# A change to a kernel

A Trainium2 kernel in raw Bass for eight cores. Each change is traced through the code before it is run; then its result is given, and at the end why.

## The inputs

From the reference program:

~~~python
D_MODEL = 1024
BATCH = 8
SEQ = 2048
DEPTH = 2
DEC_BATCH = 128
DEC_SEQ = 8
PAST_LEN = 16384
PAGE_SIZE = 128
MIX = D_MODEL
W_A = MIX // 4
W_B = MIX // 4
W_C = MIX // 4
W_D = MIX - W_A - W_B - W_C
K_A = 3
H_B = 4
DV = W_B // H_B
DK = DV // 2
GATE_RANK = 16
GATE_TAU = 16.0
GLA_CHUNK = 16
K_C = 31
H_D = 4
D_CHUNK = 128
D_FF = 4 * D_MODEL
ALPHA = (2 * DEPTH) ** 0.25
BETA = (8 * DEPTH) ** -0.25
LN_EPS = 1e-5
SEG = (3 * W_A, H_B * DK, H_B * DK, W_B, W_B, GATE_RANK, 2 * W_C, 2 * W_D)
IN_COLS = int(sum(SEG))
SPLIT_AT = tuple(int(s) for s in np.cumsum(SEG)[:-1])
kernel_name = 'hymba_style_conv_gla_conformer_gmlp_step'
def setup_inputs(seed: int = 0) -> dict:
    key = jax.random.key(seed)
    ks = jax.random.split(key, 32)
    def nrm(k, shape, s):
        return jax.random.normal(k, shape, jnp.float32) * s
    return {
        'x_prompt': nrm(ks[0], (BATCH, SEQ, D_MODEL), 1.0),
        'x_sample': nrm(ks[1], (DEC_BATCH, DEC_SEQ, D_MODEL), 1.0),
        'state_conv_a': nrm(ks[2], (DEPTH, DEC_BATCH, K_A - 1, W_A), 1.0),
        'state_gla': nrm(ks[3], (DEPTH, DEC_BATCH, H_B, DK, DV), 0.5),
        'state_conv_c': nrm(ks[4], (DEPTH, DEC_BATCH, K_C - 1, W_C), 0.5),
        'w_in': nrm(ks[5], (DEPTH, D_MODEL, IN_COLS), D_MODEL ** -0.5),
        'a_conv_w': nrm(ks[6], (DEPTH, K_A, W_A), K_A ** -0.5),
        'b_gate_w2': nrm(ks[7], (DEPTH, GATE_RANK, H_B * DK), GATE_RANK ** -0.5),
        'b_gate_b': nrm(ks[8], (DEPTH, H_B * DK), 0.01),
        'b_norm_g': 1.0 + nrm(ks[9], (DEPTH, W_B), 0.01),
        'c_conv_w': nrm(ks[10], (DEPTH, K_C, W_C), K_C ** -0.5),
        'c_conv_b': nrm(ks[11], (DEPTH, W_C), 0.01),
        'c_ln_g': 1.0 + nrm(ks[12], (DEPTH, W_C), 0.01),
        'c_ln_b': nrm(ks[13], (DEPTH, W_C), 0.01),
        'd_ln_g': 1.0 + nrm(ks[14], (DEPTH, W_D), 0.01),
        'd_ln_b': nrm(ks[15], (DEPTH, W_D), 0.01),
        'd_ws': nrm(ks[16], (DEPTH, H_D, D_CHUNK, D_CHUNK), D_CHUNK ** -0.5),
        'd_bs': 1.0 + nrm(ks[17], (DEPTH, H_D, D_CHUNK), 0.01),
        'w_out': nrm(ks[18], (DEPTH, MIX, D_MODEL), BETA * MIX ** -0.5),
        'ln1_g': 1.0 + nrm(ks[19], (DEPTH, D_MODEL), 0.01),
        'ln1_b': nrm(ks[20], (DEPTH, D_MODEL), 0.01),
        'w_ff1': nrm(ks[21], (DEPTH, D_MODEL, D_FF), D_MODEL ** -0.5),
        'w_ff2': nrm(ks[22], (DEPTH, D_FF, D_MODEL), BETA * D_FF ** -0.5),
        'ln2_g': 1.0 + nrm(ks[23], (DEPTH, D_MODEL), 0.01),
        'ln2_b': nrm(ks[24], (DEPTH, D_MODEL), 0.01),
    }
~~~

## The kernel

This version passes the check below. Parts that the changes do not touch are left out, as marked.

~~~python
import os
import numpy as np
import ml_dtypes
from contextlib import ExitStack
import concourse.bass as bass
import concourse.mybir as mybir
from concourse.bass_utils import run_bass_kernel_spmd
F32 = mybir.dt.float32
BF16 = mybir.dt.bfloat16
ALU = mybir.AluOpType
AF = mybir.ActivationFunctionType
AX = mybir.AxisListType
# ... lines 13 to 19 stand in the diff
SMP = 2
MSTART = -0.1
FSTART = 0.0
# ... lines 23 to 29 stand in the diff
def I(name, *a, **k):
    return lambda e: getattr(e, name)(*a, **k)
class Op:
    __slots__ = ("eng", "fns", "reads", "writes", "deps", "signal", "cnt", "dkey", "didx", "cost",
                 "lat", "nbytes", "key", "tab", "seq", "left", "succ", "ready", "order", "edges", "beg", "fin", "alt", "held", "adj")
    def __init__(self, eng, fns, reads, writes, dkey, cost, lat, nbytes, tab):
        self.eng = eng
        self.fns = fns
# ... lines 38 to 43 left out
        self.dkey = dkey
# ... lines 45 to 58 left out
class Prog:
# ... lines 60 to 69 left out
    def add(self, eng, fns, reads=(), writes=(), dkey=None, cost=100.0, lat=60.0, nbytes=0, tab=None):
# ... lines 71 to 74 left out
        if not isinstance(fns, list):
            fns = [fns]
# ... lines 77 to 104 left out
    def pe(self, mms, reads=(), writes=()):
        cost = sum(c for _, c in mms)
        return self.add("pe", [f for f, _ in mms], reads, writes, cost=cost, lat=200.0)
    def act(self, fn, reads=(), writes=(), n=512, tab=None):
        return self.add("act", fn, reads, writes, cost=190.0 + 0.833 * n, lat=60.0, tab=TABLES.get(tab))
    def dve(self, fn, reads=(), writes=(), n=512, rate=1.1):
        return self.add("dve", fn, reads, writes, cost=140.0 + rate * n, lat=60.0)
    def either(self, afn, vfn, reads=(), writes=(), n=512, rate=1.1):
        op = self.act(afn, reads, writes, n)
        op.alt = ("dve", [vfn], 140.0 + rate * n)
        return op
    def pool(self, fn, reads=(), writes=(), n=64):
        return self.add("pool", fn, reads, writes, cost=800.0 + 2.3 * n, lat=60.0)
    def dma(self, q, out, in_, reads=(), writes=(), dkey=None, nbytes=65536, **kw):
        cost = 1300.0 if q == "pool" else 70.0
        return self.add(q, I("dma_start", out=out, in_=in_, **kw), reads, writes, dkey=(q, dkey), cost=cost,
                        lat=3000.0, nbytes=nbytes)
# ... lines 122 to 274 left out
    def emit(self, block):
        emap = {"pe": "tensor", "act": "scalar", "dve": "vector", "pool": "gpsimd", "sp": "sync"}
        prog = self
        def mk(ename):
            def body(eng):
                waited = {}
                for op in prog.ops[ename]:
                    need = {}
                    for d in op.edges:
                        if d.dkey is not None:
                            s = prog.dsem[d.dkey]
                            v = 16 * d.didx
                            k = ("d", d.dkey)
                        else:
                            s = prog.esem[d.eng]
                            v = d.cnt
                            k = ("e", d.eng)
                        if need.get(k, (None, 0))[1] < v:
                            need[k] = (s, v)
                    for k, (s, v) in need.items():
                        if waited.get(k, 0) >= v:
                            continue
                        eng.wait_ge(s, v)
                        waited[k] = v
                    for f in op.fns:
                        ins = f(eng)
                    if op.dkey is not None:
                        ins.then_inc(prog.dsem[op.dkey], 16)
                    elif op.signal:
                        ins.then_inc(prog.esem[ename], 1)
                if ename == "sp":
                    for k, lst in prog.dkeys.items():
                        v = 16 * len(lst)
                        if waited.get(("d", k), 0) < v:
                            eng.wait_ge(prog.dsem[k], v)
            return body
# ... lines 311 to 323 left out
    def k(self, lo=0, hi=None):
        if hi is None:
            hi = self.n
        b0 = self.boff + lo * self.esz
        b1 = self.boff + hi * self.esz
        return [(self.ns, g) for g in range(b0 // GR, (b1 - 1) // GR + 1)]
    def ap(self, off, dims, parts=128, p0=0):
        return bass.AP(self.t, p0 * self.pstride + self.off + off, [[self.pstride, parts]] + [list(d) for d in dims])
    def c(self, c0, n, parts=128, p0=0):
        return self.ap(c0, [[1, n]], parts, p0)
    def sub(self, lo, n):
        return Buf(self.t, self.pstride, self.off + lo, n, self.esz, self.ns, self.boff + lo * self.esz)
def mm(out, lhsT, rhs, n, start, stop, fp32=False, **kw):
    c = max(n, 56) / 2.4 + 2.5
    return (I("matmul", out, lhsT, rhs, start=start, stop=stop, **kw), c * 4 if fp32 else c)
# ... lines 339 to 341 left out
def build_program():
    nc = bass.Bass("TRN2", target_bir_lowering=False)
    def din(name, shape, dt=F32):
        return nc.dram_tensor(name, shape, dt, kind="ExternalInput")
    def dout(name, shape):
        return nc.dram_tensor(name, shape, F32, kind="ExternalOutput")
    def dint(name, shape, dt):
        return nc.dram_tensor(name, shape, dt, kind="Internal")
# ... lines 350 to 359 left out
    gw2_d = din("gw2", [2, 16, 128])
# ... lines 361 to 384 left out
    def DAP(t, off, dims):
        return bass.AP(t, off, [list(d) for d in dims])
    st = ExitStack()
    with st:
        P = Prog(nc)
        def mk(name, n, dt):
            t = st.enter_context(nc.sbuf_tensor("s_" + name, [128, n], dt))
            esz = 4 if dt == F32 else 2
            return Buf(t, n, 0, n, esz, name, 0)
        NTX = 640
        xbMs = [mk("xbM%d" % i, 8 * (512, NTX)[i == SMP % 2], BF16) for i in range(2)]
        xbF = mk("xbF", 8 * NTX, BF16)
        ymixs = [mk("ymix%d" % i, 8 * (512, NTX)[i == SMP % 2], BF16) for i in range(2)]
        hbuf = mk("hbuf", 8 * NTX, BF16)
        accr = [mk("acc%d" % i, 1024, F32) for i in range(6)]
        fring = [mk("fr%d" % i, 4096, BF16) for i in range(3)]
        mring = [mk("mr%d" % i, WCOLS, BF16) for i in range(2)]
        lngs = [mk("lng%d" % i, 2048, F32) for i in range(2)]
# ... lines 403 to 409 stand in the diff
        trilb = mk("trilb", 128, BF16)
        sblkb = mk("sblkb", 128, BF16)
        hm4 = mk("hm4", 4, F32)
        bmk = mk("bmk", 256, BF16)
        rmask = mk("rmask", 256, BF16)
        tokm = mk("tokm", 16, F32)
        cvec = mk("cvec", 2 * NCV, F32)
        ngb = mk("ngb", 2, F32)
        gw2 = mk("gw2", 128, F32)
        dlng = mk("dlng", 2 * 256, F32)
# ... lines 420 to 428 stand in the diff
        scr_t = st.enter_context(nc.sbuf_tensor("scr", [128, SCRB // 2], BF16))
        scr_h = {BF16: scr_t, F32: scr_t.bitcast(F32)}
        class Arena:
# ... lines 432 to 436 left out
            def carve(self, n, dt):
                esz = 4 if dt == F32 else 2
                b0 = (self.top + 63) // 64 * 64
                self.top = b0 + n * esz
                assert self.top <= self.size, ("scratch overflow", self.top)
                return Buf(self.hs[dt], self.size // esz, b0 // esz, n, esz, self.ns, b0)
# ... lines 443 to 449 left out
            def c(self, c0, n, parts=128, p0=0):
                return self.f.c(c0, n, parts, p0)
            def ap(self, off, dims, parts=128, p0=0):
                return self.f.ap(off, dims, parts, p0)
            def k(self, *a):
                return self.key
        banks = [Bank(i) for i in range(8)]
        ctr = {"M": 0, "F": 0, "ev": 0}
        def mbank():
            ctr["M"] += 1
            return banks[ctr["M"] % 4]
# ... lines 461 to 463 left out
        def evac(out_ap, in_ap, reads, writes, n, eng=None):
            P.either(I("activation", out_ap, in_ap, AF.Copy), I("tensor_copy", out_ap, in_ap), reads, writes, n)
        MT = [[(1024, 1552)], [(512, 1024)], [(0, 512)], [(1552, 2064)], [(2064, 2576)]]
        def w_src(l, ti):
            if ti < 5:
                parts, o = [], 0
# ... lines 470 to 485 left out
        def w_load(kind, S, l, ti):
# ... lines 487 to 497 left out
            parts, n = w_src(l, ti)
# ... lines 499 to 517 left out
        def w_next(ti, gate):
            parts, n = w_src(1, ti)
# ... lines 520 to 525 left out
        def cload(buf, src, q="sp", parts=128, dims=None):
            P.dma(q, buf.ap(0, dims if dims else [[1, buf.n]], parts=parts), src, [], buf.k(), dkey=("c", buf.ns))
# ... lines 528 to 530 left out
        for c in range(4):
            P.dma("sp", accr[c].c(0, 1024), DAP(xp_d, c * 128 * 1024, [[1024, 128], [1, 1024]]), [], accr[c].k(),
                  dkey=("acc", c), nbytes=1 << 19)
        def consts():
            cload(cvec, DAP(cvec_d, 0, [[NCV, 128], [128 * NCV, 2], [1, NCV]]), dims=[[NCV, 2], [1, NCV]])
            cload(rmask, rmask_d.ap())
            cload(hm4, hm4_d.ap())
            for l in range(2):
                P.dve(I("tensor_scalar", ngb.c(l, 1), cvec.c(l * NCV + 6, 1), -1.0, None, ALU.mult),
                      cvec.k(), ngb.k(), 1)
            cload(bmk, bm_d.ap(), "pool")
            cload(trilb, tril_d.ap(), "pool")
# ... lines 543 to 551 stand in the diff
            cload(dlng, DAP(dln_d, l * 512, [[0, 128], [1, 512]]))
            cload(dbias, DAP(dbt_d, l * 4 * 128 * 128, [[128, 128], [128 * 128, 4], [1, 128]]), dims=[[128, 4], [1, 128]])
            wst = lngs[1].sub(0, 1024) if l == 0 else Arena(27 * 1024).carve(8 * 128, F32)
            P.dma("sp", wst.ap(0, [[128, 8], [1, 128]]), DAP(dwst_d, l * 8 * 128 * 128, [[128, 128], [128 * 128, 8], [1, 128]]),
# ... lines 556 to 558 left out
        def rsqrt_small(out_ap, var_ap, tmp, n, reads, writes):
            P.dve(I("tensor_scalar", tmp.c(0, n), var_ap, 1.0, EPS, ALU.mult, ALU.add), reads, tmp.k(0, n), n)
# ... lines 561 to 569 left out
        def emit_M(S, l):
            has_s = S == SMP
            last = S == NSB - 1
            xb_i = mcnt[0] % 2
            xbM = xbMs[xb_i]
            ymix = ymixs[xb_i]
            XS = xbM.n // 8
            mcnt[0] += 1
            nP = 512
            NT = nP + (128 if has_s else 0)
            NCH = NT // 128
            TT = [(0, 512, "p")] + ([(512, 128, "s")] if has_s else [])
            cv = lambda col: cvec.c(l * NCV + col, 1)
            def chs(t0, n):
                return range(t0 // 128, (t0 + n) // 128)
            def kx(t0, n):
                return [("xbM", xb_i, c) for c in chs(t0, n)]
            def ky(part, t0, n):
                return [("ym", xb_i, part, c) for c in chs(t0, n)]
            def mm_fm(wb, nco, cc0, ccn, t0, n, pb, k2=()):
                P.pe([mm(pb.c(0, n, parts=ccn), wb.ap(kc * nco + cc0, [[1, ccn]]), xbM.c(kc * XS + t0, n), n,
                         kc == 0, kc == 7) for kc in range(8)], wb.k() + kx(t0, n) + list(k2), pb.k())
# ... lines 592 to 594 left out
            def cview(buf, j, L, H, t0, n, kind, shift=0):
                if kind == "p":
                    return buf.ap(j * L + t0 + shift, [[1, n]])
                return buf.ap(j * L + H + nP + shift, [[H + 8, 16], [1, 8]])
            def kcv(buf, j, L, H, t0, n, kind, lo, hi):
                if kind == "p":
                    return buf.k(j * L + t0 + lo, j * L + t0 + n + hi)
                return buf.k(j * L + H + nP, j * L + H + nP + 16 * (H + 8))
            def tview(buf, base, n, kind):
                if kind == "p":
                    return buf.ap(base, [[1, n]])
                return buf.ap(base, [[8, 16], [1, 8]])
# ... lines 607 to 613 left out
            for c in range(NCH):
                if l == 0 and S == 0:
                    s_ = hbuf.sub(1024 * c, 1024)
                    P.act(I("activation", s_.c(0, 512), acc_of(S, l, c).c(0, 512), AF.Copy), acc_of(S, l, c).k(), s_.k(0, 512), 512)
                    P.dve(I("tensor_copy", s_.c(512, 512), acc_of(S, l, c).c(512, 512)), acc_of(S, l, c).k(), s_.k(512, 1024), 512)
                    sk = s_.k()
                else:
                    s_ = ymix.sub(c * 1024, 1024)
                    sk = sorted({("ym", xb_i, e // XS, e % XS // 128) for e in range(c * 1024, c * 1024 + 1024, 128)})
                    P.dma("sp", s_.c(0, 1024), DAP((xb0_d, xb1_d)[l], gid(S, c) * 128 * 1024, [[1024, 128], [1, 1024]]),
                          [("xb0", S, c // 4)] if l == 0 else [("xb1", gid(S, c))], sk, dkey=("xin", c), nbytes=1 << 18)
                pb = mbank()
                P.pe([tr(pb.b.c(fc * 128, 128), s_.c(fc * 128, 128), identb.c(0, 128), 128) for fc in range(8)],
# ... lines 627 to 633 stand in the diff
            keT = arB.carve(NT, BF16)
            gsb = arB.carve(2 * NT, BF16)
            vtm = arB.carve(NCH * 256, BF16)
            ketm = arB.carve(NCH * 128, BF16)
            elast = arB.carve(32, F32)
# ... lines 639 to 642 left out
            zlr = arB.carve(NT, F32)
# ... lines 644 to 649 left out
            Sbdb = arB.carve(4 * 256, BF16)
            arT = Arena(mT)
            mQ = arB.top
            sq_ = [arB.carve(512, F32) for _ in range(2)]
            arQ = Arena(mQ)
# ... lines 655 to 665 stand in the diff
                      pb.k() + ngb.k(), kt, n, AF.Exp)
                P.act(I("activation", B3.c(t0, n), B3.c(t0, n), AF.Ln, bias=1.0, scale=1.0), kt, kt, n, AF.Ln)
                for c in chs(t0, n):
                    P.dve(I("tensor_tensor_scan", B4.c(c * 128, 128), rmask.c(0 if c < 4 else 128, 128), B3.c(c * 128, 128), 0.0,
                            ALU.mult, ALU.add), rmask.k() + B3.k(c * 128, c * 128 + 128), B4.k(c * 128, c * 128 + 128), 128, 2.1)
                P.act(I("activation", B3.c(t0, n), B4.c(t0, n), AF.Exp, scale=-1.0 / 16.0), k4, kt, n, AF.Exp)
                P.act(I("activation", B4.c(t0, n), B4.c(t0, n), AF.Exp, scale=1.0 / 16.0), k4, k4, n, AF.Exp)
                if kind == "p":
                    P.dve(I("tensor_copy", elast.ap(0, [[1, 4]]), B3.ap(127, [[128, 4]])), kt, elast.k(), 4)
                else:
                    P.dve(I("tensor_copy", elast.ap(8, [[1, 16]]), B3.ap(512 + 7, [[8, 16]])), kt, elast.k(), 16)
            pairs = [(0, 2), (2, 2)] + ([(4, 1)] if has_s else [])
# ... lines 678 to 689 left out
            ar = Arena(16 * 1024 if has_s else 20 * 1024 + 512)
# ... lines 691 to 752 left out
            if has_s or last:
# ... lines 754 to 761 left out
                if has_s:
                    P.dma("sp", DAP(nas_d, l * 32 * 256, [[256, 32], [1, 256]]), stg_a.c(0, 256, parts=32), stg_a.k(), [], dkey="nas")
                else:
                    P.dma("sp", DAP(nap_d, l * 512, [[256, 2], [1, 256]]), stg_a.c(0, 256, parts=2), stg_a.k(), [], dkey="nap")
            for h in range(4):
                P.either(I("activation", keTm.c(h * NT, NT), keT.c(0, NT), AF.Copy, scale=hm4.c(h, 1)),
                         I("tensor_scalar", keTm.c(h * NT, NT), keT.c(0, NT), hm4.c(h, 1), None, ALU.mult),
                         keT.k() + hm4.k(), keTm.k(h * NT, h * NT + NT), NT, 0.4)
            for (t0, n, kind) in TT:
                pb = mbank()
                c0 = t0 // 128
# ... lines 773 to 779 stand in the diff
                     keTm.k() + qeT.k(c * 128, c * 128 + 128), pa.k())
                mk_ = trilb if kind == "p" else sblkb
                t_, a_ = ta_[0], attm[c % 2]
                evac(t_.c(0, 512), pa.c(0, 512), pa.k(), t_.k(), 512)
# ... lines 784 to 786 left out
            def intra(po, o, c, a_):
                return [mm(po.c(o + h * 64, 64), a_.c(h * 128, 128), vtm.c(c * 256 + h * 64, 64), 64, False, h == 3,
                           skip_group_check=True) for h in range(4)]
            def finish(po, c, m, pi):
# ... lines 791 to 793 left out
                P.dve(I("tensor_reduce", ss.c(s0, m * 4), sq.ap(0, [[64, m * 4], [1, 64]]), AX.X, ALU.add),
                      sq.k(0, m * 256), ss.k(), m * 256)
                P.dve(I("tensor_scalar", ss.c(s0, m * 4), ss.c(s0, m * 4), 1.0 / 64.0, EPS, ALU.mult, ALU.add), ss.k(), ss.k(), 8)
# ... lines 797 to 799 left out
                pt = mbank()
                P.pe([tr(pt.b.c((j * m + i) * 128, 128), on.c(i * 256 + j * 128, 128), identb.c(0, 128), 128)
                      for j in range(2) for i in range(m)], on.k(0, m * 256) + identb.k(), pt.k())
                for j in range(2):
                    P.dve(I("scalar_tensor_tensor", ymix.c((2 + j) * XS + c * 128, m * 128), pt.b.c(j * m * 128, m * 128),
# ... lines 805 to 811 stand in the diff
                pd = mbank()
                P.pe([mm(pd.c(0, 256), ketm.c(c * 128, 128), vtm.c(c * 256, 256), 256, True, True)],
                     ketm.k(c * 128, c * 128 + 128) + vtm.k(c * 256, c * 256 + 256), pd.k())
# ... lines 815 to 824 stand in the diff
                P.pe([mm(po.c(o, 256), qeT.c(c * 128, 128), Sbdb.c(c * 256, 256), 256, True, False, skip_group_check=True)]
                     + intra(po, o, c, a_),
                     qeT.k(c * 128, c * 128 + 128) + Sbdb.k(c * 256, c * 256 + 256) + a_.k() + vtm.k(c * 256, c * 256 + 256), po.k())
                if o:
                    finish(po, c - 1, 2, c // 2)
# ... lines 830 to 836 stand in the diff
                S0b = [arT.carve(4 * 256, BF16) for _ in range(2)]
                ketms = [arQ.carve(4 * 128, BF16) for _ in range(2)]
                qeTs = [arQ.carve(4 * 128, BF16) for _ in range(2)]
                reds = arB.carve(2 * 64, F32)
                P.dma("sp", S0c.ap(0, [[64, 16], [1, 64]]), DAP(stg_d, l * 16 * 8192, [[64, 128], [8192, 16], [1, 64]]),
                      [], S0c.k(), dkey="stg", nbytes=1 << 20)
                a_ = scores(c, "s")
                po = mbank()
# ... lines 845 to 855 left out
                for rd in range(8):
# ... lines 857 to 864 left out
                    for h in range(4):
                        P.dve(I("tensor_tensor", reds.ap(0, [[64, 2], [1, 64]], parts=32, p0=32 * h),
                                pd.ap(64 * h, [[256, 2], [1, 64]], parts=32, p0=32 * h),
                                S0c.ap(rd * 128, [[64, 2], [1, 64]], parts=32, p0=32 * h), ALU.add),
                              pd.k() + kr, reds.k(), 128)
                    P.dve(I("tensor_tensor", S0c.ap(rd * 128, [[64, 2], [1, 64]]), reds.ap(0, [[64, 2], [1, 64]]),
                            elast.ap(8 + rd * 2, [[1, 2], [0, 64]]), ALU.mult), reds.k() + elast.k(), kr, 128)
                P.dma("sp", DAP(ngs_d, l * 16 * 8192, [[64, 128], [8192, 16], [1, 64]]), S0c.ap(0, [[64, 16], [1, 64]]),
                      S0c.k(), [], dkey="ngs", nbytes=5 << 20)
# ... lines 874 to 890 stand in the diff
                cv32 = ar.carve(2 * 512, F32)
# ... lines 892 to 904 stand in the diff
                          [], stc_st.k(), dkey="stc", nbytes=480 * 1024)
                    for grp in range(4):
                        for j in range(2):
# ... lines 908 to 915 stand in the diff
                for (t0, n, kind) in TT:
                    for j in range(2):
                        pb = mbank()
                        mm_fm(w4, nco4, j * 128, 128, t0, n, pb)
                        if l == 0 and S < NSB - 1 and j == 0 and kind == "p":
# ... lines 921 to 924 left out
                            P.dma("pool", DAP(xb0_d, (S + 1) * 512 * 1024, [[1024, 512], [1, 1024]]),
                                  DAP(xp_d, (S + 1) * 512 * 1024, [[1024, 512], [1, 1024]]), [g], [("xb0", S + 1, 0)],
                                  dkey=("xb0", S), nbytes=5 << 19)
                            if S + 1 == SMP:
                                P.dma("pool", DAP(xb0_d, 2048 * 1024, [[1024, 128], [1, 1024]]), xs_d.ap(), [g],
                                      [("xb0", S + 1, 1)], dkey=("xb0s", S), nbytes=5 << 17)
                        P.either(I("activation", ca32.c(j * NT + t0, n), pb.c(0, n), AF.Copy, scale=0.5),
                                 I("tensor_scalar", ca32.c(j * NT + t0, n), pb.c(0, n), 0.5, None, ALU.mult), pb.k(),
                                 ca32.k(j * NT + t0, j * NT + t0 + n), n)
                    for j in range(2):
                        pb = mbank()
                        mm_fm(w4, nco4, 256 + j * 128, 128, t0, n, pb)
# ... lines 937 to 944 stand in the diff
                        if kind == "s":
# ... lines 946 to 990 stand in the diff
                        pb = mbank()
                        P.pe([tr(pb.c(0, 128, parts=30), cst.c(j * 158, 30), ident32.c(0, 128), 128, True)], cst.k() + ident32.k(), pb.k())
                        evac(stg_c.c(j * 128, 128, parts=30), pb.c(0, 128, parts=30), pb.k(), stg_c.k(j * 128, j * 128 + 128), 128)
                    P.dma("sp", DAP(ncp_d, l * 30 * 256, [[256, 30], [1, 256]]), stg_c.c(0, 256, parts=30), stg_c.k(), [], dkey="ncp")
                if has_s:
                    for j in range(2):
                        pb = mbank()
                        P.pe([tr(pb.c(0, 128), cst.c(j * 158 + 30, 128), ident32.c(0, 128), 128, True)], cst.k() + ident32.k(), pb.k())
                        evac(stg_c2.c(j * 128, 128), pb.c(0, 128), pb.k(), stg_c2.k(j * 128, j * 128 + 128), 128)
                    for q in range(16):
                        P.dma("sp", DAP(ncs_d, l * 480 * 256 + q * 30 * 256 + 22 * 256, [[256, 8], [1, 256]]),
                              stg_c2.c(0, 256, parts=8, p0=8 * q), stg_c2.k(), [], dkey=("ncs", q))
            def mixer_d():
# ... lines 1004 to 1006 left out
                ar = Arena(16 * 1024 if has_s else 20 * 1024 + 512)
                if S == 0 and l == 0:
                    ar = Arena(0, xbF, "xbFa")
# ... lines 1010 to 1066 left out
        def load_acc(S, l, c):
            if l == 0:
                src = xs_d.ap() if c == 4 else DAP(xp_d, (S * 512 + c * 128) * 1024, [[1024, 128], [1, 1024]])
                rk = []
            else:
                src = DAP(x2_d, gid(S, c) * 128 * 1024, [[1024, 128], [1, 1024]])
# ... lines 1073 to 1076 left out
        def emit_F(S, l, win):
            has_s = S == SMP
            y_i = fcnt[0] % 2
            ymix = ymixs[y_i]
            fcnt[0] += 1
            NT = 512 + (128 if has_s else 0)
            NCH = NT // 128
            TT = [(0, 512)] + ([(512, 128)] if has_s else [])
            TH = [(0, 256), (256, 256)] + ([(512, 128)] if has_s else [])
            def chs(t0, n):
                return range(t0 // 128, (t0 + n) // 128)
            def lnload(which):
                if S == 0:
                    P.dma("sp", lngs[which].c(0, 2048), DAP(lnv_d, (l * 4 + 2 * which) * 1024, [[0, 128], [1, 2048]]), [],
# ... lines 1091 to 1098 stand in the diff
                a = acc_of(S, l, c)
                P.dve(I("tensor_scalar", f.c(12, 1), f.c(0, 1), f.c(1, 1), 1.0 / 1024.0, ALU.add, ALU.mult), f.k(), f.k(), 1)
                P.dve(I("tensor_scalar", f.c(13, 1), f.c(12, 1), f.c(12, 1), EPS, ALU.mult, ALU.subtract), f.k(), f.k(), 1)
                P.dve(I("tensor_scalar", f.c(15, 1), f.c(2, 1), f.c(3, 1), 1.0 / 1024.0, ALU.add, ALU.mult), f.k(), f.k(), 1)
                P.dve(I("tensor_tensor", f.c(13, 1), f.c(15, 1), f.c(13, 1), ALU.subtract), f.k(), f.k(), 1)
                P.pool(I("tensor_tensor", f.c(14, 1), f.c(13, 1), cNH.c(0, 1), ALU.pow), f.k() + cNH.k(), f.k(), 1)
                P.dve(I("scalar_tensor_tensor", a.c(0, 1024), a.c(0, 1024), f.c(12, 1), lng.c(0, 1024), ALU.subtract, ALU.mult),
                      a.k() + f.k() + lng.k(), a.k(), 1024)
                P.dve(I("scalar_tensor_tensor", a.c(0, 1024), a.c(0, 1024), f.c(14, 1), lng.c(1024, 1024), ALU.mult, ALU.add),
# ... lines 1108 to 1128 left out
            for c in range(NCH):
                for ch in range(2):
# ... lines 1131 to 1134 left out
                    P.dve(I("scalar_tensor_tensor", a.c(0, 512), a.c(0, 512), ALPHA, pb.c(0, 512), ALU.mult, ALU.add,
                            accum_out=fst.c(c * 16 + ch, 1)), a.k() + pb.k(), a.k() + fst.k(c * 16, c * 16 + 16), 600)
# ... lines 1137 to 1139 left out
            for half in range(4):
# ... lines 1141 to 1159 left out
                for ch in range(2):
                    w2 = w_load("F", S, l, 7 + half * 4 + 2 + ch)[0]
                    for c in range(NCH):
# ... lines 1163 to 1176 left out
                        else:
                            P.dve(I("scalar_tensor_tensor", a.c(0, 512), a.c(0, 512), 1.0, pb.c(0, 512), ALU.mult, ALU.add,
                                    accum_out=fst.c(c * 16 + ch, 1)), a.k() + pb.k(), a.k() + fst.k(c * 16, c * 16 + 16), 600)
                            sq(c, ch, pb)
                            if ch == 1:
                                ln(c, 1, l == 1)
                                if l == 1:
                                    dst = ys_d.ap() if c == 4 else DAP(yp_d, (S * 512 + c * 128) * 1024, [[1024, 128], [1, 1024]])
# ... lines 1185 to 1191 left out
        for i, (S, l) in enumerate(order):
# ... lines 1193 to 1202 left out
def _consts():
# ... lines 1204 to 1213 left out
    c["tokm"] = (p[:, None] // 8 == np.arange(16)[None, :]).astype(np.float32)
    return c
def _cvec(inp, l):
    def fm(v, nchunk):
        return np.asarray(v, np.float32).reshape(nchunk, 128).T
    cols = []
    aw = np.asarray(inp["a_conv_w"][l], np.float32)
    for j in range(2):
        for k in range(3):
            cols.append(aw[k, j * 128:(j + 1) * 128][:, None])
# ... lines 1224 to 1235 stand in the diff
def _dbt(inp):
    bs = np.asarray(inp["d_bs"], np.float32)
    out = np.zeros((2, 2, 2, 128, 128), np.float32)
    for l in range(2):
        for j in range(2):
            for gg in range(2):
                out[l, 0, j, 64 * gg:64 * gg + 64, :] = bs[l, 2 * j + gg][None, :]
                out[l, 1, j, 64 * gg:64 * gg + 64, :] = np.tile(bs[l, 2 * j + gg, :8], 16)[None, :]
    return np.ascontiguousarray(out.reshape(8, 128, 128))
def _dwst(inp):
    ws = np.asarray(inp["d_ws"], np.float32)
# ... lines 1247 to 1275 left out
def kernel(**inp):
    inp = {k: np.asarray(v) for k, v in inp.items()}
# ... lines 1278 to 1293 left out
    return tuple(np.ascontiguousarray(o, dtype=np.float32) for o in outs)
~~~

## The check

Each version is built for the chip and then run in the instruction-level simulator with its race detector on. The run must end, and the outputs must be finite and agree with the reference within bounds. A version can fail by a data race, a semaphore race, a deadlock, NaN or inf, wrong values, a read of memory that it has not written, or a refusal by the build. The simulator fills memory that was never written with NaN and refuses most reads of bytes that still belong to an earlier tile.

## Change 1, to the kernel above

~~~diff
--- before.py
+++ after.py
@@ -13,7 +13,7 @@
 DEPTH = 2
 ALPHA = float((2 * DEPTH) ** 0.25)
 EPS = 1e-5
-NCV = 77
+NCV = 149
 GR = 64
 ENGS = ("pe", "act", "dve", "pool", "sp")
 NSB = 4
@@ -23,7 +23,7 @@
 FLAST = -0.2
 NBIG = 12
 NCB = 2
-NSR = 3
+NSR = 2
 WCOLS = 4224
 LEAD = {"sp": 45000.0, "pool": 60000.0}
 TABLES = {AF.Exp: {6}, AF.Ln: {6}, AF.Silu: {18}, AF.Tanh: {11, 18}, AF.Gelu_apprx_tanh: {11}}
@@ -403,7 +403,8 @@
         castbs = [mk("castb%d" % i, 1024, BF16) for i in range(NCB)]
         sring = [mk("sring%d" % i, 512, F32) for i in range(NSR)]
         diagA = mk("diagA", 6 * 128, BF16)
-        diagC = mk("diagC", 62 * 128, BF16)
+        diagC = mk("diagC", 64 * 128, BF16)
+        ident2 = mk("ident2", 64, F32)
         ident32 = mk("ident32", 128, F32)
         identb = mk("identb", 128, BF16)
         onesb = mk("onesb", 128, BF16)
@@ -420,9 +421,10 @@
         dbias = mk("dbias", 2 * 2 * 128, F32)
         wsT = mk("wsT", 2 * 4 * 128, BF16)
         stA = mk("stA", 2 * 2 * 2, BF16)
-        stC = mk("stC", 2 * 2 * 30, BF16)
-        Sbd32 = mk("Sbd32", 2 * 256, F32)
+        stC = mk("stC", 2 * 4 * 15, BF16)
+        Sbd32 = mk("Sbd32", 256, F32)
         cNH = mk("cNH", 8, F32)
+        junk = mk("junk", 512, BF16)
         cEPS = mk("cEPS", 1, F32)
         fst = mk("fst", 5 * 16, F32)
         SCRB = 31 * 1024 + 768
@@ -543,9 +545,11 @@
             cload(sblkb, sblk_d.ap(), "pool")
             cload(tokm, tokm_d.ap())
         P.dve(I("memset", cNH.c(0, 8), -0.5), (), cNH.k(), 8)
+        P.dve(I("memset", gw2.c(0, 128), 0.0), (), gw2.k() + [("gwz", 0)], 128)
         P.dve(I("memset", cEPS.c(0, 1), EPS), (), cEPS.k(), 1)
-        P.dve(I("memset", onesb.c(0, 128), 1.0), (), onesb.k(), 128)
-        P.dve(I("memset", Sbd32.c(0, 512), 0.0), (), Sbd32.k(), 512)
+        P.dve([I("memset", onesb.c(0, 128), 0.0), I("memset", onesb.c(0, 64, 64), 1.0), I("memset", onesb.c(64, 64, 64, 64), 1.0)],
+              (), onesb.k(), 400)
+        P.dve(I("tensor_tensor", ident2.c(0, 64), ident32.c(0, 64), ident32.c(64, 64), ALU.add), ident32.k(), ident2.k(), 64)
         P.dve(I("memset", stA.c(0, 8), 0.0), (), stA.k(), 8)
         P.dve(I("memset", stC.c(0, 120), 0.0), (), stC.k(), 120)
         def d_consts(l):
@@ -627,7 +631,9 @@
                      sk + identb.k(), pb.k())
                 evac(xbM.ap(c * 128, [[XS, 8], [1, 128]]), pb.b.ap(0, [[128, 8], [1, 128]]), pb.k(), [("xbM", xb_i, c)], 1024)
             if S == 0:
-                cload(gw2, DAP(gw2_d, l * 16 * 128, [[128, 16], [1, 128]]), parts=16)
+                for q in range(4):
+                    P.dma("sp", gw2.c(0, 128, parts=16, p0=32 * q + 16), DAP(gw2_d, l * 16 * 128, [[128, 16], [1, 128]]),
+                          [("gwz", 0)], gw2.k() if q == 0 else [("gw2q", q)], dkey=("gw2", q))
             w0, nco0, k20 = w_load("M", S, l, 0)
             arB = Arena(0)
             qeT = arB.carve(NT, BF16)
@@ -655,11 +661,12 @@
             on_ = [arB.carve(512, BF16) for _ in range(2)]
             for (t0, n, kind) in TT:
                 pb = mbank()
-                mm_fm(w0, nco0, 512, 16, t0, n, pb, k20)
-                evac(zlr.c(t0, n, parts=16), pb.c(0, n, parts=16), pb.k(), zlr.k(t0, t0 + n), n)
+                P.pe([mm(pb.c(0, n, parts=32, p0=32 * (kc % 4)), w0.ap(kc * nco0 + 496, [[1, 32]]), xbM.c(kc * XS + t0, n), n,
+                         kc < 4, kc >= 4) for kc in range(8)], w0.k() + kx(t0, n) + list(k20), pb.k())
+                evac(zlr.c(t0, n), pb.c(0, n), pb.k(), zlr.k(t0, t0 + n), n)
                 pb = mbank()
-                P.pe([mm(pb.c(0, n), gw2.c(0, 128, parts=16), zlr.c(t0, n, parts=16), n, True, True, True)],
-                     gw2.k() + zlr.k(t0, t0 + n), pb.k())
+                P.pe([mm(pb.c(0, n), gw2.c(0, 128), zlr.c(t0, n), n, True, True, True)],
+                     gw2.k() + [("gw2q", q) for q in range(1, 4)] + zlr.k(t0, t0 + n), pb.k())
                 kt = B3.k(t0, t0 + n)
                 k4 = B4.k(t0, t0 + n)
                 P.act(I("activation", B3.c(t0, n), pb.c(0, n), AF.Exp, bias=ngb.c(l, 1), scale=-1.0),
@@ -773,7 +780,9 @@
                 P.pe([tr(pb.b.c((c - c0) * 128, 128), keT.c(c * 128, 128), identb.c(0, 128), 128) for c in chs(t0, n)],
                      keT.k(t0, t0 + n) + identb.k(), pb.k())
                 evac(ketm.c(c0 * 128, n), pb.b.c(0, n), pb.k(), ketm.k(c0 * 128, c0 * 128 + n), n)
-            P.dve(I("tensor_copy", Sbdb.c(0, 256), Sbd32.c(l * 256, 256)), Sbd32.k(l * 256, l * 256 + 256), Sbdb.k(0, 256), 256)
+            if S == 0:
+                P.dve(I("memset", Sbd32.c(0, 256), 0.0), (), Sbd32.k(), 256)
+            P.dve(I("tensor_copy", Sbdb.c(0, 256), Sbd32.c(0, 256)), Sbd32.k(), Sbdb.k(0, 256), 256)
             def scores(c, kind):
                 pa = mbank()
                 P.pe([mm(pa.c(h * 128, 128), keTm.c(h * NT + c * 128, 128), qeT.c(c * 128, 128), 128, True, True) for h in range(4)],
@@ -805,7 +814,7 @@
                             cv(7 + j), gsb.c(j * NT + c * 128, m * 128), ALU.mult, ALU.mult),
                           pt.k() + cvec.k() + gsb.k(j * NT + c * 128, j * NT + (c + m) * 128),
                           ky(2 + j, c * 128, m * 128), m * 128)
-            kS = Sbd32.k(l * 256, l * 256 + 256)
+            kS = Sbd32.k()
             po = None
             for c in range(4):
                 a_ = scores(c, "p")
@@ -815,10 +824,10 @@
                 t1 = t1_[c % 2]
                 P.dve(I("scalar_tensor_tensor", t1.c(0, 256), pd.c(0, 256), elast.c(c, 1), bmk.c(0, 256),
                         ALU.mult, ALU.mult), pd.k() + elast.k() + bmk.k(), t1.k(), 256)
-                P.dve(I("scalar_tensor_tensor", Sbd32.c(l * 256, 256), Sbd32.c(l * 256, 256), elast.c(c, 1), t1.c(0, 256),
+                P.dve(I("scalar_tensor_tensor", Sbd32.c(0, 256), Sbd32.c(0, 256), elast.c(c, 1), t1.c(0, 256),
                         ALU.mult, ALU.add), kS + elast.k() + t1.k(), kS, 256)
                 if c < 3:
-                    evac(Sbdb.c((c + 1) * 256, 256), Sbd32.c(l * 256, 256), kS, Sbdb.k((c + 1) * 256, (c + 2) * 256), 256)
+                    evac(Sbdb.c((c + 1) * 256, 256), Sbd32.c(0, 256), kS, Sbdb.k((c + 1) * 256, (c + 2) * 256), 256)
                 o = (c % 2) * 256
                 if o == 0:
                     po = mbank()
@@ -830,7 +839,7 @@
             if last:
                 for h in range(4):
                     P.dma("sp", DAP(ngp_d, l * 8192 + h * 2048, [[64, 32], [1, 64]]),
-                          Sbd32.c(l * 256 + h * 64, 64, parts=32, p0=32 * h), kS, [], dkey="ngp")
+                          Sbd32.c(h * 64, 64, parts=32, p0=32 * h), kS, [], dkey="ngp")
             if has_s:
                 c = 4
                 S0c = arB.carve(16 * 64, F32)
@@ -874,17 +883,18 @@
             def mixer_c():
                 w4, nco4, _ = w_load("M", S, l, 3)
                 if S == 0:
-                    for j in range(2):
-                        for (k0, k1) in ((0, 8), (8, 16), (16, 24), (24, 31)):
-                            P.dve(I("tensor_tensor", diagC.ap((j * 31 + k0) * 128, [[128, k1 - k0], [1, 128]]),
-                                    ident32.ap(0, [[0, k1 - k0], [1, 128]]),
-                                    cvec.ap(l * NCV + 9 + j * 31 + k0, [[1, k1 - k0], [0, 128]]), ALU.mult),
-                                  ident32.k() + cvec.k(), diagC.k((j * 31 + k0) * 128, (j * 31 + k1) * 128), (k1 - k0) * 128)
-                LC = 30 + nP + (16 * 38 if has_s else 0)
+                    for g in range(4):
+                        for q in range(2):
+                            P.dve(I("tensor_tensor", diagC.ap(g * 2048 + q * 64, [[128, 16], [1, 64]]),
+                                    ident2.ap(0, [[0, 16], [1, 64]]),
+                                    cvec.ap(l * NCV + 9 + g * 32 + q * 16, [[1, 16], [0, 64]]), ALU.mult),
+                                  ident2.k() + cvec.k(), diagC.k(g * 2048, g * 2048 + 2048), 1024)
+                LC = 15 + nP // 2 + (16 * 19 if has_s else 0)
+                HS = 15 + nP // 2
                 first = S == 0 and l == 0
                 ar = Arena(14 * 1024 if first else 0)
                 ca32 = ar.carve(2 * NT, F32)
-                gCb = ar.carve(2 * LC, BF16)
+                gP = ar.carve(4 * LC, BF16)
                 cst = ar.carve(2 * 158, F32)
                 if not first:
                     sgt2 = [ar.carve(512, F32) for _ in range(2)]
@@ -892,13 +902,15 @@
                 cb16 = ar.carve(2 * 512, BF16)
                 csq = ar.carve(2 * 512, BF16)
                 ar2 = Arena(0, hbuf, "hbuf") if first else ar
-                mean = ar2.carve(512, F32)
-                msq = ar2.carve(512, F32)
-                rstd = ar2.carve(512, F32)
+                mean = ar2.carve(256, F32)
+                msq = ar2.carve(256, F32)
+                rstd = ar2.carve(256, F32)
                 if first:
                     sgt2 = [ar2.carve(512, F32) for _ in range(2)]
-                for j in range(2):
-                    P.dve(I("tensor_copy", gCb.c(j * LC, 30), stC.c((l * 2 + j) * 30, 30)), stC.k(), gCb.k(j * LC, j * LC + 30), 30)
+                for g in range(4):
+                    P.dve(I("tensor_copy", gP.c(g * LC, 15), stC.c((l * 4 + g) * 15, 15)), stC.k(), gP.k(g * LC, g * LC + 15), 15)
+                def kgs(g):
+                    return gP.k(g * LC + HS, g * LC + LC)
                 if has_s:
                     stc_st = cv32
                     P.dma("sp", stc_st.ap(0, [[256, 4], [1, 256]], parts=120), DAP(stc_d, l * 480 * 256, [[256, 120], [120 * 256, 4], [1, 256]]),
@@ -908,8 +920,11 @@
                             pb = mbank()
                             P.pe([tr(pb.c(0, 120), stc_st.ap(grp * 256 + j * 128, [[1, 128]], parts=120), ident32.ap(0, [[1, 120]], parts=120), 120, True)],
                                  stc_st.k(grp * 256, grp * 256 + 256) + ident32.k(), pb.k())
-                            evac(gCb.ap(j * LC + 30 + nP + grp * 4 * 38, [[38, 4], [1, 30]]), pb.ap(0, [[30, 4], [1, 30]]), pb.k(),
-                                 gCb.k(j * LC + 30 + nP, j * LC + 30 + nP + 16 * 38), 120)
+                            for hf in range(2):
+                                for s in range(2):
+                                    g = 2 * j + hf
+                                    evac(gP.ap(g * LC + HS + grp * 4 * 19, [[19, 4], [1, 15]], parts=64, p0=64 * s),
+                                         pb.ap(s, [[30, 4], [2, 15]], parts=64, p0=64 * hf), pb.k(), kgs(g), 60)
                     P.dma("sp", DAP(ncs_d, l * 480 * 256, [[30 * 256, 16], [1, 22 * 256]]),
                           DAP(stc_d, l * 480 * 256 + 8 * 256, [[30 * 256, 16], [1, 22 * 256]]), [], [], dkey="ncs0")
                     stg_c2 = ar.carve(256, F32)
@@ -937,8 +952,20 @@
                         sgt = sgt2[j]
                         P.act(I("activation", sgt.c(0, n), pb.c(0, n), AF.Tanh, scale=0.5), pb.k(), sgt.k(), n, AF.Tanh)
                         kca = ca32.k(j * NT + t0, j * NT + t0 + n)
-                        P.dve(I("scalar_tensor_tensor", cview(gCb, j, LC, 30, t0, n, kind, shift=30), tview(sgt, 0, n, kind), 1.0,
-                                tview(ca32, j * NT + t0, n, kind), ALU.add, ALU.mult), sgt.k() + kca, kcv(gCb, j, LC, 30, t0, n, kind, 30, 30), n)
+                        for hf in range(2):
+                            g = 2 * j + hf
+                            for s in range(2):
+                                if kind == "p":
+                                    o = gP.ap(g * LC + 15, [[1, n // 2]], parts=64, p0=64 * s)
+                                    a = sgt.ap(s, [[2, n // 2]], parts=64, p0=64 * hf)
+                                    b = ca32.ap(j * NT + t0 + s, [[2, n // 2]], parts=64, p0=64 * hf)
+                                    kg = gP.k(g * LC + 15, g * LC + HS)
+                                else:
+                                    o = gP.ap(g * LC + HS + 15, [[19, 16], [1, 4]], parts=64, p0=64 * s)
+                                    a = sgt.ap(s, [[8, 16], [2, 4]], parts=64, p0=64 * hf)
+                                    b = ca32.ap(j * NT + t0 + s, [[8, 16], [2, 4]], parts=64, p0=64 * hf)
+                                    kg = kgs(g)
+                                P.dve(I("scalar_tensor_tensor", o, a, 1.0, b, ALU.add, ALU.mult), sgt.k() + kca, kg, n // 2)
                         if kind == "p" and last:
                             P.dve(I("scalar_tensor_tensor", cst.c(j * 158, 30), sgt.c(482, 30), 1.0, ca32.c(j * NT + 482, 30), ALU.add, ALU.mult),
                                   sgt.k() + kca, cst.k(), 30)
@@ -946,45 +973,68 @@
                             P.dve(I("scalar_tensor_tensor", cst.c(j * 158 + 30, 128), sgt.c(0, 128), 1.0, ca32.c(j * NT + t0, 128), ALU.add, ALU.mult),
                                   sgt.k() + kca, cst.k(), 128)
                 if not last:
-                    for j in range(2):
-                        P.dve(I("tensor_copy", stC.c((l * 2 + j) * 30, 30), gCb.c(j * LC + nP, 30)),
-                              gCb.k(j * LC + nP, j * LC + nP + 30), stC.k(), 30)
+                    for g in range(4):
+                        P.dve(I("tensor_copy", stC.c((l * 4 + g) * 15, 15), gP.c(g * LC + nP // 2, 15)),
+                              gP.k(g * LC + nP // 2, g * LC + HS), stC.k(), 15)
                 for (t0, n, kind) in TT:
+                    h = n // 2
                     for j in range(2):
                         pb = mbank()
-                        P.pe([mm(tview(pb.f, 0, n, kind), diagC.c((j * 31 + k) * 128, 128), cview(gCb, j, LC, 30, t0, n, kind, shift=k),
-                                 n, k == 0, k == 30) for k in range(31)],
-                             diagC.k(j * 31 * 128, (j + 1) * 31 * 128) + kcv(gCb, j, LC, 30, t0, n, kind, 0, 30), pb.k())
-                        P.either(I("activation", cv32.c(j * 512, n), pb.c(0, n), AF.Identity, bias=cv(71 + j), scale=1.0),
-                                 I("tensor_scalar", cv32.c(j * 512, n), pb.c(0, n), cv(71 + j), None, ALU.add),
-                                 pb.k() + cvec.k(), cv32.k(j * 512, j * 512 + n), n)
-                        P.either(I("activation", csq.c(j * 512, n), cv32.c(j * 512, n), AF.Square),
-                                 I("tensor_tensor", csq.c(j * 512, n), cv32.c(j * 512, n), cv32.c(j * 512, n), ALU.mult),
-                                 cv32.k(j * 512, j * 512 + n), csq.k(j * 512, j * 512 + n), n)
-                        P.either(I("activation", cb16.c(j * 512, n), cv32.c(j * 512, n), AF.Copy),
-                                 I("tensor_copy", cb16.c(j * 512, n), cv32.c(j * 512, n)), cv32.k(j * 512, j * 512 + n),
-                                 cb16.k(j * 512, j * 512 + n), n, 0.52)
+                        for hf in range(2):
+                            g = 2 * j + hf
+                            if kind == "p":
+                                kg = gP.k(g * LC, g * LC + HS)
+                                src = lambda d: gP.c(g * LC + d, h)
+                                dst = pb.c(hf * h, h)
+                            else:
+                                kg = kgs(g)
+                                src = lambda d: gP.ap(g * LC + HS + d, [[19, 16], [1, 4]])
+                                dst = pb.ap(hf * h, [[4, 16], [1, 4]])
+                            P.pe([mm(dst, diagC.c(g * 2048 + d * 128, 128), src(d), h, d == 0, d == 15) for d in range(16)],
+                                 diagC.k(g * 2048, g * 2048 + 2048) + kg, pb.k())
+                        c0, c1 = j * n, j * n + n
+                        P.dve(I("tensor_tensor", cv32.ap(c0, [[h, 2], [1, h]]), pb.ap(0, [[h, 2], [1, h]]),
+                                cvec.ap(l * NCV + 137 + 2 * j, [[1, 2], [0, h]]), ALU.add),
+                              pb.k() + cvec.k(), cv32.k(c0, c1), n)
+                        P.either(I("activation", csq.c(c0, n), cv32.c(c0, n), AF.Square),
+                                 I("tensor_tensor", csq.c(c0, n), cv32.c(c0, n), cv32.c(c0, n), ALU.mult),
+                                 cv32.k(c0, c1), csq.k(c0, c1), n)
+                        P.either(I("activation", cb16.c(c0, n), cv32.c(c0, n), AF.Copy),
+                                 I("tensor_copy", cb16.c(c0, n), cv32.c(c0, n)), cv32.k(c0, c1),
+                                 cb16.k(c0, c1), n, 0.52)
                     p1 = mbank()
-                    P.pe([mm(p1.c(0, n), onesb.c(0, 128), cb16.c(j * 512, n), n, j == 0, j == 1) for j in range(2)],
-                         onesb.k() + cb16.k(), p1.k())
-                    p2 = mbank()
-                    P.pe([mm(p2.c(0, n), onesb.c(0, 128), csq.c(j * 512, n), n, j == 0, j == 1) for j in range(2)],
-                         onesb.k() + csq.k(), p2.k())
+                    P.pe([mm(p1.c(0, h), onesb.c(0, 128), cb16.c(g * h, h), h, g == 0, g == 3) for g in range(4)]
+                         + [mm(p1.c(256, h), onesb.c(0, 128), csq.c(g * h, h), h, g == 0, g == 3) for g in range(4)],
+                         onesb.k() + cb16.k() + csq.k(), p1.k())
                     inv = 1.0 / 256.0
-                    P.either(I("activation", mean.c(0, n), p1.c(0, n), AF.Copy, scale=inv),
-                             I("tensor_scalar", mean.c(0, n), p1.c(0, n), inv, None, ALU.mult), p1.k(), mean.k(), n)
-                    P.act(I("activation", msq.c(0, n), p1.c(0, n), AF.Square, scale=inv), p1.k(), msq.k(), n)
-                    P.dve(I("scalar_tensor_tensor", rstd.c(0, n), p2.c(0, n), inv, msq.c(0, n), ALU.mult, ALU.subtract),
-                          p2.k() + msq.k(), rstd.k(), n)
-                    P.act(I("activation", rstd.c(0, n), rstd.c(0, n), AF.Ln, bias=cEPS.c(0, 1), scale=1.0), rstd.k() + cEPS.k(), rstd.k(), n, AF.Ln)
-                    P.act(I("activation", rstd.c(0, n), rstd.c(0, n), AF.Exp, scale=-0.5), rstd.k(), rstd.k(), n, AF.Exp)
+                    P.either(I("activation", mean.c(0, h), p1.c(0, h), AF.Copy, scale=inv),
+                             I("tensor_scalar", mean.c(0, h), p1.c(0, h), inv, None, ALU.mult), p1.k(), mean.k(), h)
+                    P.act(I("activation", msq.c(0, h), p1.c(0, h), AF.Square, scale=inv), p1.k(), msq.k(), h)
+                    P.dve(I("scalar_tensor_tensor", rstd.c(0, h), p1.c(256, h), inv, msq.c(0, h), ALU.mult, ALU.subtract),
+                          p1.k() + msq.k(), rstd.k(), h)
+                    P.act(I("activation", rstd.c(0, h), rstd.c(0, h), AF.Ln, bias=cEPS.c(0, 1), scale=1.0), rstd.k() + cEPS.k(), rstd.k(), h, AF.Ln)
+                    P.act(I("activation", rstd.c(0, h), rstd.c(0, h), AF.Exp, scale=-0.5), rstd.k(), rstd.k(), h, AF.Exp)
                     for j in range(2):
                         tmpn = sgt2[j]
-                        P.dve(I("tensor_tensor", tmpn.c(0, n), cv32.c(j * 512, n), mean.c(0, n), ALU.subtract),
-                              cv32.k(j * 512, j * 512 + n) + mean.k(), tmpn.k(), n)
-                        P.dve(I("tensor_tensor", tmpn.c(0, n), tmpn.c(0, n), rstd.c(0, n), ALU.mult), tmpn.k() + rstd.k(), tmpn.k(), n)
-                        P.act(I("activation", ymix.c((4 + j) * XS + t0, n), tmpn.c(0, n), AF.Silu, bias=cv(75 + j), scale=cv(73 + j)),
-                              tmpn.k() + cvec.k(), ky(4 + j, t0, n), n, AF.Silu)
+                        c0, c1 = j * n, j * n + n
+                        two = [[h, 2], [1, h]]
+                        bc = [[0, 2], [1, h]]
+                        P.dve(I("tensor_tensor", tmpn.ap(0, two), cv32.ap(c0, two), mean.ap(0, bc), ALU.subtract),
+                              cv32.k(c0, c1) + mean.k(), tmpn.k(), n)
+                        P.dve(I("tensor_tensor", tmpn.ap(0, two), tmpn.ap(0, two), rstd.ap(0, bc), ALU.mult), tmpn.k() + rstd.k(), tmpn.k(), n)
+                        for hf in range(2):
+                            g = 2 * j + hf
+                            fns = []
+                            for q in range(2):
+                                if kind == "p":
+                                    o = ymix.ap((4 + j) * XS + t0 + q, [[2, h]], parts=64, p0=64 * hf)
+                                    i_ = tmpn.ap(hf * h, [[1, h]], parts=64, p0=64 * q)
+                                else:
+                                    o = ymix.ap((4 + j) * XS + t0 + q, [[8, 16], [2, 4]], parts=64, p0=64 * hf)
+                                    i_ = tmpn.ap(hf * h, [[4, 16], [1, 4]], parts=64, p0=64 * q)
+                                fns.append(I("activation", o, i_, AF.Silu, bias=cvec.c(l * NCV + 145 + g, 1, 64, 64 * q),
+                                             scale=cvec.c(l * NCV + 141 + g, 1, 64, 64 * q)))
+                            P.act(fns, tmpn.k() + cvec.k(), ky(4 + j, t0, n) if hf else ky(4 + j, t0, n), 2 * h + 228, AF.Silu)
                 if last:
                     stg_c = ar.carve(256, F32)
                     for j in range(2):
@@ -1091,8 +1141,8 @@
                           lngs[which].k(), dkey=("lng", which), nbytes=1 << 20)
             def sq(c, ch, pb):
                 a = acc_of(S, l, c).sub(ch * 512, 512)
-                P.act(I("activation", pb.c(0, 512), a.c(0, 512), AF.Square, accum_out=fst.c(c * 16 + 2 + ch, 1)), a.k(),
-                      fst.k(c * 16, c * 16 + 16) + pb.k(), 700)
+                P.act(I("activation", junk.c(0, 512), a.c(0, 512), AF.Square, accum_out=fst.c(c * 16 + 2 + ch, 1)), a.k(),
+                      fst.k(c * 16, c * 16 + 16) + junk.k(), 700)
             def ln(c, which, last):
                 lng = lngs[which]
                 f = fst.sub(c * 16, 16)
@@ -1224,12 +1274,19 @@
     cols.append(np.asarray(inp["b_gate_b"][l], np.float32)[:, None])
     cols.append(fm(inp["b_norm_g"][l], 2))
     cw = np.asarray(inp["c_conv_w"][l], np.float32)
-    for j in range(2):
-        for k in range(31):
-            cols.append(cw[k, j * 128:(j + 1) * 128][:, None])
-    cols.append(fm(inp["c_conv_b"][l], 2))
-    cols.append(fm(inp["c_ln_g"][l], 2))
-    cols.append(fm(inp["c_ln_b"][l], 2))
+    for g in range(4):
+        w = cw[:, g * 64:(g + 1) * 64]
+        for q in range(2):
+            tap = np.zeros((2, 64, 16), np.float32)
+            for s in range(2):
+                for d in range(16):
+                    k = 2 * d + s - q
+                    if 0 <= k < 31:
+                        tap[s, :, d] = w[k]
+            cols.append(tap.reshape(128, 16))
+    for name in ("c_conv_b", "c_ln_g", "c_ln_b"):
+        v = np.asarray(inp[name][l], np.float32).reshape(4, 64).T
+        cols.append(np.concatenate([v, v], axis=0))
     out = np.concatenate(cols, axis=1)
     assert out.shape == (128, NCV), out.shape
     return out
~~~

### Trace

**Step 1. Inventory, in diff order.**
- `NCV` 77→149: columns of `cvec`. `NSR` 3→2: one `sring` slot fewer.
- `diagC` 64*128; new `ident2` [128,64] F32; new `junk` [128,512] BF16.
- `stC` becomes 2*4*15; `Sbd32` loses its layer dimension.
- New memset of `gw2`; `onesb` becomes block-diagonal through three memsets in one op; `ident2` is an add of the halves of `ident32`.
- `gw2` is loaded four times at partitions 32q+16.
- The gate matmul writes four PSUM quadrants; the second gate matmul contracts over 128 rows.
- `Sbd32` is cleared at S==0; its indices lose `l*256`.
- Mixer C: `gCb` becomes `gP`, four groups of 64 channels with time parity in the upper partition half; taps, evacuations, statistics, normalisation and Silu follow.
- `sq` writes `junk` instead of the bank. `_cvec` builds the new columns.

**Step 2. Space.** Bytes per partition: `cvec` +576, `diagC` +512, `ident2` +256, `junk` +1024, `sring` −2048, `Sbd32` −1024. The net is −704. `gP` with a sample tile is 4*(15+256+304)*2 = 4600 bytes, and `gCb` was 2*1150*2 = 4600. Without it both are 2168. The statistics buffers shrink. Space does not grow.

**Step 3. `cvec` columns.** 6+1+2 = 9, then 4 groups * 2 * 16 = 128 reach 137, then bias 137..140, gain 141..144, shift 145..148. The total is 149, which the assert checks. The uses `137 + 2 * j`, `141 + g`, `145 + g` agree.

**Step 4. Gate weights.** Does any DMA race the memset? The memset writes `gw2.k() + [("gwz", 0)]`; each DMA lists `[("gwz", 0)]` as read. The q=0 DMA writes `gw2.k()`, the others `("gw2q", q)`, and the matmul reads all of them. At l=1 the reload meets those reads as write-after-read on every q. Rows 32q..32q+15 stay zero. Ordered.

**Step 5. Gate matmul.** Tile 0 is columns 1024..1552, 528 wide, with the rank-16 gate at 512..527. `kc * nco0 + 496` with 32 columns takes 16 foreign columns then the 16 gate columns, and ends exactly at 528. kc=0 writes partitions 0..31 with start, kc=3 writes 96..127 with start, kc=4 adds to 0..31, kc=7 to 96..127. Four groups are open in one bank, each in its own quadrant. The Trainium skill's PSUM page says a first matmul clears bits over the bank times the quadrants written, and that groups in different quadrants are independent. Each quadrant holds a partial sum of two kc, and the second matmul sums four quadrants through replicated `gw2` rows; foreign rows meet zeros and are finite. The full `zlr` is evacuated first. Output starts 0, 32, 64, 96 are legal column tiles by the tensor page. How the group check treats interleaved quadrants is not visible.

**Step 6. `onesb`.** `I("memset", onesb.c(0, 128), 0.0), I("memset", onesb.c(0, 64, 64), 1.0), I("memset", onesb.c(64, 64, 64, 64), 1.0)` run in one op. `for f in op.fns: ins = f(eng)` puts no wait between them, and `then_inc` is on the last. The later two overwrite bytes of the first. The skill calls VectorE's queue strict FIFO, and the hazard it measures is a read of a preceding result, not a second write. So the write order is the program order as far as the pages show, but no semaphore orders it; whether the race detector demands one is not shown. The third starts in another quadrant and would be held; the second is not. This remains a live risk of a data race. The values, if ordered, give a sum over 64 channels within each parity half. Other users of `onesb` would lie in omitted code; printed users are only mixer C.

**Step 7. `ident2`.** It needs `ident32` loaded earlier in program order. `consts` does not load it; the load lies in omitted lines. The read lists `ident32.k()`, so it is ordered if the load precedes it. Both inputs start at partition 0.

**Step 8. `Sbd32` shared.** Do two layers interleave? `diagC` has no layer dimension in the passing code and is built only `if S == 0`, so all S of one layer must precede the next layer's S=0 for it to have passed. The memset at S==0 then clears the state in time, and its write waits on the `ngp` DMAs, which read `kS`. The order list itself is omitted.

**Step 9. Convolution indices.** `gP` column j in half s holds time 2(j−15)+s. Output parity q, position i, tap d reads column i+d, time 2i+2d−30+s; the needed time is 2i+q−30+k. Hence k = 2d+s−q, as `_cvec` has it. Cases d=0,s=0,q=1 (k=−1) and d=15,s=1,q=0 (k=31) are zero. Prompt reads end at 15+255 = 270, and HS is 271. Sample reads end at 15+3 = 18 in a pitch of 19. History evacuation takes `pb.ap(s, [[30, 4], [2, 15]])`, parity s of 30. `stC` saves columns 256..270, the last 15 pairs. Every read column of `gP` is written.

**Step 10. Partition moves.** The product reads `sgt` and `ca32` at 64*hf and writes at 64*s; its two SBUF inputs share a start quadrant. Silu reads input, bias and scale at 64*q and writes at 64*hf with time step 2. The two Silu instructions in one list write interleaved, disjoint elements. Both hf ops write the same `ky` keys.

**Step 11. PSUM groups.** `pb` runs hf=0 taps 0..15 to stop, then hf=1 in the other 256 columns; the second start clears bits but leaves finished data. `p1` does likewise at columns 0 and 256. The combined bias add reads one PSUM and one SBUF tensor.

**Step 12. Cross-engine bank reads.** Four sample evacuations now read one `pb` through `either`, and `rstd` reads `p1` beside `mean`. With ACT and DVE together on one bank and quadrant, the PSUM page warns of a collision, reads included. Groups 0 and 1 write separate `gP` granules, so those keys do not serialise them. The passing code also had `mean` and `msq` reading one bank, so ordering must come from omitted bank handling; this stays open, not closed.

**Step 13. `junk`, names.** `junk` is written only by ACT under its own key; the accumulator goes to `fst`, F32. The new local `g` in `mixer_c` meets `[g]`, whose assignment is likely in omitted 921–924.

**Step 14. Weighing.** No wrong index, unwritten byte or missing key was found. Ahead of the rest stands the unsynchronised overlapping memsets (Step 6), then the bank reads (Step 12), then the four interleaved quadrant groups (Step 5). None is certain. The riskiest new access is the quadrant-wise gate product, closed by `kc < 4, kc >= 4` with outputs at `32 * (kc % 4)`. The forecast is a pass, with a data race as the main alternative.

Verdict before the run: it passes the check (chance of passing: 62 in 100).

### Result

The version failed with a data race.

~~~text
RaceCondition: Single-core race (core 0)
WRITE(s_onesb) without proper synchronization with prior op WRITE(s_onesb) which is DVE instruction #4, but this WRITE is only synchronized with DVE instructions through #0.
Prior Instruction I-13867 : DVE Memset out=[dt.bfloat16@s_onesb_set:[[128, 128], [1, 128]]] mode=Const constant=0 
Current Instruction I-13868 : DVE Memset out=[dt.bfloat16@s_onesb_set:[[128, 64], [1, 64]]] mode=Const constant=16256 
~~~

## Trying a fix

Step 6 found it: prior I-13867 is the zero memset over `[[128, 128], [1, 128]]`, DVE #4, and current I-13868 is the 64 by 64 memset, synchronized only through #0. A repair must make the writes disjoint or put a wait or an explicit drain between them; disjoint quarters need no wait.

~~~diff
--- before.py
+++ after.py
@@ -548,5 +548,6 @@
         P.dve(I("memset", gw2.c(0, 128), 0.0), (), gw2.k() + [("gwz", 0)], 128)
         P.dve(I("memset", cEPS.c(0, 1), EPS), (), cEPS.k(), 1)
-        P.dve([I("memset", onesb.c(0, 128), 0.0), I("memset", onesb.c(0, 64, 64), 1.0), I("memset", onesb.c(64, 64, 64, 64), 1.0)],
+        P.dve([I("memset", onesb.c(64, 64, 64), 0.0), I("memset", onesb.c(0, 64, 64, 64), 0.0),
+               I("memset", onesb.c(0, 64, 64), 1.0), I("memset", onesb.c(64, 64, 64, 64), 1.0)],
               (), onesb.k(), 400)
         P.dve(I("tensor_tensor", ident2.c(0, 64), ident32.c(0, 64), ident32.c(64, 64), ALU.add), ident32.k(), ident2.k(), 64)
~~~

Four memsets now each write one 64 by 64 quarter, so every byte of `onesb` is written once and no pair needs a wait. The last still signals for the in-order queue. Space and keys stay. Hidden risks remain: the interleaved Silu writes, whose elements are disjoint, the bank reads of Step 12 and the quadrant groups of Step 5. A pass is more likely than not. Chance of passing: 74 in 100.

The patched version passed the check.

The run confirms that four memsets of one quarter each end the report, so the patch cures the fault: the same `onesb` values, no byte written twice, no wait added and no part of the change given up. It does not single out the other hunks that the forecast lists, which passed only together with the rest; the patched version was not run on a chip. No other printed op hands VectorE more than one instruction.

## Why change 1 failed

The deciding rule comes from the message: two writes of the same bytes on one DVE queue count as unordered without a wait or an explicit drain between them. `emit` can supply none inside an op, since its waits stand before the op's first function. Before the change, `I("memset", onesb.c(0, 128), 1.0)` was the only instruction of its op, so no second write met it there.

For a chip it is unclear. The Trainium skill's VectorE page measures stale same-engine reads after writes, and its PSUM page calls the queue strict FIFO; the two overlapping writes were not run on a chip. The VectorE page's held model suggests the second memset need not be held, since its output starts in the same quadrant.

The trace in hindsight. Step 6 found the lines and the missing wait and kept them as a live risk, but left the rule open: "whether the race detector demands one is not shown". Step 14 called the overlap "the unsynchronised overlapping memsets", said "None is certain" and forecast a pass, with a data race as the main alternative. What was assumed is that queue order orders completed writes. The check announces a race detector, waits between instructions of one engine are often required because the pipelines are deep, and in this hunk the overlap is certain on every schedule. Step 14 also named the gate product "the riskiest new access", although the fault lay in the memsets that it had just ranked first.

Step 12 compares the new evacuations with ACT and DVE sharing a bank and leaves it open. The patched version keeps those lines and passed, so no run shows a fault there. The same holds for Step 5's quadrant groups.

Step 10 is right that the two Silu instructions share no element: offset q=0 or 1 with step 2. That disjointness is exactly what the memsets lacked, and the comparison was not made.

To carry over. When one op of this builder holds several VectorE instructions, check that none of them overwrites or reads bytes that an earlier one writes, because `emit` puts no wait between the functions of one op. The message shows that the detector does not take queue order as ordering two writes, and a read of a result just written needs a wait on the chip as well.
